# A change to a kernel

A Trainium2 kernel in raw Bass. Each change is traced through the code before it is run; then its result is given, and at the end why.

## The inputs

From the reference program:

~~~python
D_MODEL = 2048
BATCH = 1
SEQ = 256
DEPTH = 1
HEAD_DIM = 128
A_HEADS = 12
DILATED_PATTERNS = ((128, 1), (512, 4), (2048, 16))
B_HEADS = 8
M_HEADS = 4
M_HEAD_DIM = 256
MEM_LEN = 256
A_WIDTH = A_HEADS * HEAD_DIM
B_WIDTH = B_HEADS * HEAD_DIM
M_WIDTH = M_HEADS * M_HEAD_DIM
N_BRANCH = 3
BLK = 128
REL_BUCKETS = 32
REL_MAX_DIST = 2048
EPS = 1e-6
IN_WIDTHS = (A_WIDTH, A_WIDTH, A_WIDTH, A_WIDTH,
             B_WIDTH, B_WIDTH, B_WIDTH, B_WIDTH, B_HEADS,
             M_WIDTH, M_WIDTH, N_BRANCH * D_MODEL)
IN_COLS = 4 * A_WIDTH + 4 * B_WIDTH + B_HEADS + 2 * M_WIDTH + N_BRANCH * D_MODEL
kernel_name = "hybrid_gated_dilated_fox_memory_block"
_drawn_inputs = setup_inputs
def setup_inputs(seed: int = 0) -> dict:
    key = jax.random.key(seed)
    ks = jax.random.split(key, 20)
    f32 = jnp.float32
    def gain(k, shape):
        return 1.0 + 0.02 * jax.random.normal(k, shape, f32)
    return {
        "x": jax.random.normal(ks[0], (BATCH, SEQ, D_MODEL), f32),
        "mem": jax.random.normal(ks[1], (BATCH, MEM_LEN, D_MODEL), f32),
        "norm_g": gain(ks[2], (DEPTH, D_MODEL)),
        "mem_norm_g": gain(ks[3], (DEPTH, D_MODEL)),
        "w_in": jax.random.normal(ks[4], (DEPTH, D_MODEL, IN_COLS), f32) * D_MODEL ** -0.5,
        "b_forget": jnp.linspace(2.0, 6.0, B_HEADS, dtype=f32)[None]
                    + 0.1 * jax.random.normal(ks[5], (DEPTH, B_HEADS), f32),
        "b_gate": 0.02 * jax.random.normal(ks[6], (DEPTH, N_BRANCH, D_MODEL), f32),
        "rel_bias": 0.1 * jax.random.normal(ks[7], (REL_BUCKETS, A_HEADS), f32),
        "q_norm_a": gain(ks[8], (DEPTH, HEAD_DIM)),
        "k_norm_a": gain(ks[9], (DEPTH, HEAD_DIM)),
        "q_norm_b": gain(ks[10], (DEPTH, HEAD_DIM)),
        "k_norm_b": gain(ks[11], (DEPTH, HEAD_DIM)),
        "q_norm_m": gain(ks[12], (DEPTH, M_HEAD_DIM)),
        "k_norm_m": gain(ks[13], (DEPTH, M_HEAD_DIM)),
        "w_mem_kv": jax.random.normal(ks[14], (DEPTH, D_MODEL, 2 * M_WIDTH), f32) * D_MODEL ** -0.5,
        "w_proj_a": jax.random.normal(ks[15], (DEPTH, A_WIDTH, D_MODEL), f32) * A_WIDTH ** -0.5,
        "w_proj_b": jax.random.normal(ks[16], (DEPTH, B_WIDTH, D_MODEL), f32) * B_WIDTH ** -0.5,
        "w_proj_m": jax.random.normal(ks[17], (DEPTH, M_WIDTH, D_MODEL), f32) * M_WIDTH ** -0.5,
        "w_out": jax.random.normal(ks[18], (DEPTH, D_MODEL, D_MODEL), f32) * D_MODEL ** -0.5,
    }
def setup_inputs(seed=0):
    import zlib
    import numpy as np
    out = dict(_drawn_inputs(seed))
    spreads = {}
    factors = {'norm_g': 8.0,
     'mem_norm_g': 8.0,
     'b_gate': 8.0,
     'rel_bias': 8.0,
     'q_norm_a': 8.0,
     'k_norm_a': 8.0,
     'q_norm_b': 8.0,
     'k_norm_b': 8.0,
     'q_norm_m': 8.0,
     'k_norm_m': 8.0}
    for name, (base, spread) in spreads.items():
        noise = np.random.default_rng([zlib.crc32(name.encode()), seed]).standard_normal(out[name].shape)
        drawn = base * np.exp(spread * noise) if base else spread * noise
        out[name] = __import__('jax').numpy.asarray(drawn.astype(out[name].dtype))
    for name, factor in factors.items():
        out[name] = (out[name] * factor).astype(out[name].dtype)
    return out
~~~

## The kernel

This version passes the check below. Parts that the changes do not touch are left out, as marked.

~~~python
import math
import numpy as np
import concourse.bass as bass
from concourse import mybir
from concourse.alu_op_type import AluOpType as ALU
F32 = mybir.dt.float32
F32R = mybir.dt.float32r
ACT = mybir.ActivationFunctionType
AX = mybir.AxisListType
P = 128
D = 2048
S = 256
TT = S // P
KT = D // P
CW = 512
A_HEADS, B_HEADS, M_HEADS, HD, MD = 12, 8, 4, 128, 256
# ... lines 17 to 23 left out
LK = 4
X_COLS = (0, 256, 512, 1024, 1536, 2048)
U_X = (None, None, 1, 3, 5)
U_SUMX = ((4, 0, 1024), (6, 1024, 512), (7, 1536, 512)), ((3, 0, 1024), (5, 1024, 512), (7, 1536, 512))
UK = 2
RING = 4
CU = KT // UK
BODY_U = 4 * CU
PROJ_K = (MW // P, AW // P, BW // P)
MERGE_U = 3 * CU + sum(PROJ_K) // UK
M_GROUPS = MW // CW
A_GROUPS = AW // CW
B_GROUPS = BW // CW
AB_GROUPS = A_GROUPS + B_GROUPS
GROUPS = M_GROUPS + AB_GROUPS
# ... lines 39 to 51 stand in the diff
U_TURN = (15, 23)
U_SCALE = 22
U_BIAS = 28
# ... lines 55 to 57 left out
U_PROBT = 9
U_PCOPY = 14
# ... lines 60 to 71 left out
def fixed(n, value):
    return isinstance(n, int) and n == value
def hybrid_block(nc, x, mem, norm_g, mem_norm_g, w_in, b_forget, b_gate, rel_bias,
# ... lines 75 to 78 left out
    hT = [sb("hT_hi", [P, KT, S], F32R), sb("hT_lo", [P, KT, S], F32R)]
    mT = [sb("mT_hi", [P, KT, S], F32R), sb("mT_lo", [P, KT, S], F32R)]
    ozT = [sb("ozT_hi", [P, sum(PROJ_K), S], F32R), sb("ozT_lo", [P, sum(PROJ_K), S], F32R)]
    raw = sb("w_raw", [P, RING, LK, CW])
    whi = sb("w_hi", [P, RING, UK, CW], F32R)
    wlo = sb("w_lo", [P, RING, UK, CW], F32R)
    group = sb("group", [P, 8 * 1024])
    def part(at, n):
        return group[:, at:at + n]
# ... lines 88 to 92 left out
    probs = part(5120, 4 * SEG).rearrange("p (h c) -> p h c", h=4)
    probs_m = part(5120, 1024).rearrange("p (h t c) -> p h t c", h=2, t=TT)
    bias = part(5120 + 4 * SEG, 4 * SEG).rearrange("p (h c) -> p h c", h=4)
    squares32 = part(5120 + 4 * SEG, 1024)
# ... lines 97 to 109 stand in the diff
    res = [r.rearrange("p (t c) -> p t c", t=TT) for r in res]
    cst = sb("cst", [P, P + S + S])
    ident = cst[:, 0:P]
    tri = cst[:, P:P + S]
    causal = cst[:, P + S:P + 2 * S]
    oh = sb("oh", [33, SEG])
    rel = sb("rel", [33, A_HEADS])
    dvec = oh[0:A_HEADS, :]
    gains = sb("gains", [P, 8])
# ... lines 119 to 127 stand in the diff
    half = sb("half", [P, 8])
    gx = sb("gx", [P, KT])
    gm = sb("gm", [P, KT])
# ... lines 131 to 133 left out
    rsx = sb("rsx", [P, 4])
# ... lines 135 to 144 left out
    crow_dram = nc.dram_tensor("forget_sums", (B_HEADS, S), F32, kind="Internal").ap()
    bias_dram = nc.dram_tensor("bias_tiles", (AB_GROUPS, P, 4, SEG), F32, kind="Internal").ap()
    turn_dram = [nc.dram_tensor(f"turned_{n}", (P, 4, 256), F32, kind="Internal").ap() for n in ("q", "k", "oz")]
    prob_dram = {k: nc.dram_tensor("turned_probs_" + k, (P, 4, n * 32), F32, kind="Internal").ap()
                 for k, n in prob_blocks.items()}
# ... lines 150 to 159 stand in the diff
    hi_done, lo_done, unit_used = sem("hi_done"), sem("lo_done"), sem("unit_used")
# ... lines 161 to 167 stand in the diff
    m_turned, m_out, m_in = sem("m_turned"), sem("m_out"), sem("m_in")
    squares, sums, means, roots = sem("squares"), sem("sums"), sem("means"), sem("roots")
    turned, turn_out = sem("turned"), sem("turn_out")
    prob_turned, prob_out, prob_in = sem("prob_turned"), sem("prob_out"), sem("prob_in")
    qT_in, kT_in, q_scaled = sem("qT_in"), sem("kT_in"), sem("q_scaled")
    z_tanh, gains_set = sem("z_tanh"), sem("gains_set")
    bias_in, bias_out, forget_out = sem("bias_in"), sem("bias_out"), sem("forget_out")
    gb_in, gate_tanh = sem("gb_in"), sem("gate_tanh")
# ... lines 176 to 184 stand in the diff
    x_c = x.rearrange("b (t p) d -> (b p) t d", p=P)
    w_in_v = w_in.rearrange("l (k p) n -> (l p) k n", p=P)
# ... lines 187 to 191 left out
    def body_chunks(kind, b):
        if kind == "m":
            return [(w_in_v[:, :, M0:], b * CW), (w_kv_v, b * CW), (w_kv_v[:, :, MW:], b * CW),
                    (w_in_v[:, :, M0 + MW:], b * CW)]
# ... lines 196 to 214 stand in the diff
                    for k in range(0, tiles, LK):
                        slot = i % RING
                        if i >= RING:
# ... lines 218 to 237 stand in the diff
                        if before is None and i == 4:
                            mem_half(1)
                            sp.dma_start(cst[:, P:], consts[:, P:]).then_inc(cst_in, 16)
                        if beside is not None:
                            beside(i)
                        i += 1
            def spread(dram, tile, signal):
                for i in range(4):
                    rows = slice(32 * i, 32 * i + 32)
                    sp.dma_start(dram[:, i].rearrange("(j p) n -> p j n", j=4),
                                 tile[rows].rearrange("p (j n) -> p j n", j=4)).then_inc(signal, 16)
            def gather(tile, dram, signal):
                sp.dma_start(tile, dram.rearrange("p i n -> p (i n)")).then_inc(signal, 16)
            def turn_write(norm, w):
                sp.wait_ge(turned, norm + 1)
# ... lines 253 to 261 left out
            def prob_turn(kind, a, i):
                if i == L_PROBT:
                    sp.wait_ge(prob_turned, a + 1)
                    spread(prob_dram[kind], prob_squares[kind], prob_out)
                if i == L_PROBT + 1:
                    sp.wait_ge(prob_out, 64 * a + 64)
                    gather(prob_squares[kind], prob_dram[kind], prob_in)
# ... lines 269 to 306 left out
            def merge(n, first, u0, before):
                c = (n - first) * CW
                views = [(w_in_v[:, :, G0 + i * D:], KT) for i in (2, 0, 1)]
# ... lines 310 to 315 stand in the diff
                loads([(w[:, :, first * CW:], c, tiles) for w, tiles in views], u0, before, beside)
            m0 = GROUPS * BODY_U
            merge(0, 0, m0, 2 * CU)
            with sp.Fori(1, NCH) as n:
# ... lines 320 to 322 left out
        def _(pool):
            pool.memset(half[:], -0.5).then_inc(pre["half"], 1)
            pool.wait_ge(pre["half"], 1)
            pool.memset(rel[32:33, :], 1.0).then_inc(pre["rel"], 1)
            pool.wait_ge(pre["rel"], 1)
            pool.wait_ge(pre["meanx"], 1)
            pool.tensor_tensor(rsx[:, 0:2], msx[:, 0:2], half[:, 0:2], ALU.pow).then_inc(pre["rootx"], 1)
            for i in range(2 * M_GROUPS):
                pool.wait_ge(means, i + 1)
                pool.tensor_tensor(rs[:, 0:4], ms[:, 0:4], half[:, 0:4], ALU.pow).then_inc(roots, 1)
                if i == 0:
                    pool.wait_ge(pre["meanm"], 1)
                    pool.wait_ge(pre["rootx"], 1)
                    pool.tensor_tensor(rsx[:, 2:4], msx[:, 2:4], half[:, 0:2], ALU.pow).then_inc(pre["rootm"], 1)
            with pool.Fori(2 * M_GROUPS, 2 * GROUPS) as i:
                pool.wait_ge(means, i + 1)
                pool.tensor_tensor(rs[:], ms[:], half[:], ALU.pow).then_inc(roots, 1)
        @block.scalar
        def _(act):
# ... lines 342 to 349 stand in the diff
                    act.wait_ge(unit_used, u0 + s - RING + 1)
                elif not fixed(u0, 0):
# ... lines 352 to 359 stand in the diff
                for i, (g, w) in enumerate(((q_norm_a, 1), (k_norm_a, 1), (q_norm_b, 1), (k_norm_b, 1),
                                            (q_norm_m, 2), (k_norm_m, 2))):
                    col = i if w == 1 else 4 + 2 * (i - 4)
                    act.dma_start(gains[:, col:col + w], g.rearrange("l (h p) -> p (l h)", p=P))\
                       .then_inc(small_in, 16)
            act.dma_start(rel[0:32, :], rel_bias).then_inc(small_in, 16)
            act.dma_start(oh[:], onehot).then_inc(small_in, 16)
            act.dma_start(bf[:], b_forget.to_broadcast([P, B_HEADS])).then_inc(small_in, 16)
            def tokens_hi(j):
                act.wait_ge(pre["gx"], 1)
# ... lines 370 to 377 stand in the diff
                act.dma_start(bias_dram[g, :, :, d0:d0 + n].rearrange("p h c -> h p c"), src).then_inc(bias_out, 16)
            def beside_first(s):
                for i, (u, c0, n) in enumerate(U_SUMX[0]):
                    if s == u:
# ... lines 382 to 389 stand in the diff
                if s == 1:
                    with nc.allow_non_contiguous_dma(reason="eight columns, once"):
                        act.dma_start(wf[:], w_in_v[:, :, F0:F0 + B_HEADS]).then_inc(wf_in, 16)
                for r in range(2):
                    for j in range(4):
                        if s == 8 + 3 * r + j // 2:
                            act.wait_ge(pre["mTp"], 4 * r + j + 1)
                            for i in range(2):
                                k = 8 * r + 2 * j + i
                                o = act.activation(mT[0][:, k], side[j][:, i * S:(i + 1) * S], ACT.Copy,
                                                   scale=gm[:, k:k + 1])
                            o.then_inc(pre["mT_hi"], 1)
                if s == 9:
                    act.wait_ge(wf_in, 16)
                    act.activation(wf_hi, wf[:], ACT.Copy).then_inc(pre["wf_hi"], 1)
                if s == 17:
                    act.wait_ge(pre["vneg"], 1)
# ... lines 407 to 422 left out
                if s in U_CROW:
                    i = U_CROW.index(s)
                    act.wait_ge(*((turn_out, 64 * 2) if i else (pre["crow_out"], 16)))
                    rows = crow_dram[4 * i:4 * i + 4].rearrange("(o h) c -> o h c", o=1)
# ... lines 427 to 450 left out
            def scale_q(kind, g):
# ... lines 452 to 460 left out
                if kind == "m":
                    for i in range(2):
                        o = act.activation(blocks[:, i::2], landed[:, i::2], ACT.Copy,
                                           scale=gq[:, AB_GROUPS + i:AB_GROUPS + i + 1])
# ... lines 465 to 486 left out
            def split_oz(k0, a, t):
                act.wait_ge(oz_in, 16 * a + 16)
                act.wait_ge(pre["fb"], 1)
                dst = ozT[0][:, bass.ds(k0, 4), t * P:(t + 1) * P].rearrange("p b (i s) -> p b i s", i=4)
                act.activation(dst, oz_landed[:, t], ACT.Copy).then_inc(oz_hi, 1)
            def attention(kind, a, k0, s):
                if s in U_PROBS:
                    exps(kind, a, U_PROBS.index(s))
                if s in U_SPLIT:
                    split_oz(k0, a, U_SPLIT.index(s))
            def body(kind, g, b, lc, attn):
                u0 = g * BODY_U
# ... lines 499 to 539 left out
            def merged_split(n, t):
                act.wait_ge(m_in, 16 * n + 16)
                act.wait_ge(unit_used, M_GROUPS * BODY_U)
                dst = mT[0][:, bass.ds(4 * n, 4), t * P:(t + 1) * P].rearrange("p b (i s) -> p b i s", i=4)
# ... lines 544 to 579 left out
            u0 = m0 + NCH * MERGE_U
            act.wait_ge(chunk_taken, 2 * (4 * GROUPS + 6 * NCH - 1))
            for n in range(NCH):
                act.dma_start(res[n], x_c[:, :, n * CW:(n + 1) * CW]).then_inc(res_in, 16)
            for s in range(NCH * CU):
# ... lines 585 to 587 left out
                if s >= CU and s % CU == 5:
                    n = s // CU - 1
                    act.wait_ge(chunk_taken, 2 * (4 * GROUPS + 6 * NCH + n + 1))
                    act.dma_start(out_v[:, :, n * CW:(n + 1) * CW], res[n]).then_inc(out_sem, 16)
            for t in range(TT):
                act.wait_ge(chunk_taken, 2 * (4 * GROUPS + 6 * NCH + NCH - 1) + t + 1)
                act.dma_start(out_v[:, t, (NCH - 1) * CW:], res[NCH - 1][:, t]).then_inc(out_sem, 16)
            act.wait_ge(out_sem, 16 * (NCH + 1))
# ... lines 596 to 601 stand in the diff
            def chain(name, n, ins):
                ins.then_inc(pre[name], 1)
                dve.wait_ge(pre[name], n)
            def token_squares(i, c0, n):
                dve.wait_ge(pre["xT"], (c0 + n) // 256)
                xr = x_sb[:, 1, c0:c0 + n]
                dve.tensor_tensor_reduce(out=xr, in0=xr, in1=xr, scale=1.0, scalar=0.0, op0=ALU.mult,
# ... lines 609 to 618 stand in the diff
                heads, dim = (4, HD) if kind == "ab" else (2, MD)
                dve.wait_ge(squares, 2 * norm + 2)
# ... lines 621 to 625 left out
            def normalise(kind, norm, w, t):
# ... lines 627 to 632 left out
                dve.scalar_tensor_tensor(qn[:, t].rearrange("p (h d) -> p h d", d=dim),
                                         acc[w][t][:].rearrange("p (h d) -> p h d", d=dim), rsx[:, x:x + 1], r,
                                         ALU.mult, ALU.mult).then_inc(chunk_taken, 1)
# ... lines 636 to 651 left out
            def logits(kind, a, step):
                dve.wait_ge(scores_done, 2 * a + step + 1)
# ... lines 654 to 658 left out
                dve.wait_ge(pv_done, 2 * a)
                dve.wait_ge(oz_out, 64 * a)
                dve.memset(spare[:, step:step + 1], 0.0)
                for h in (2 * step, 2 * step + 1):
                    for i, c0, n in ((2 * h, 0, 2 * P), (2 * h + 1, 2 * P, P)):
                        o = dve.tensor_tensor_reduce(out=probs[:, h, c0:c0 + n], in0=side[h][:, c0:c0 + n],
                                                     in1=bias[:, h, c0:c0 + n], scale=1.0, scalar=3e38,
                                                     op0=ALU.add, op1=ALU.min, accum_out=rmin[:, i:i + 1])
                o.then_inc(logits_done, 1)
            def turn_probs(kind, a):
# ... lines 669 to 674 stand in the diff
                dve.wait_ge(prob_in, 16 * a + 16)
# ... lines 676 to 689 stand in the diff
                dve.reciprocal(inv[:, 0:n], den[:, 0:n]).then_inc(inv_done, 1)
                dve.wait_ge(inv_done, a + 1)
# ... lines 692 to 695 left out
            def gate_output(kind, a, step):
                dve.wait_ge(pv_done, 2 * a + step + 1)
                dve.wait_ge(rden_done, a + 1)
                dve.wait_ge(chunk_taken, 8 * a + 8)
                for j in range(2):
                    for t in range(TT):
                        if kind == "m":
                            if j:
                                continue
                            i, c0, n, ps = 2 * step + t, step * MD, MD, side[step][:, t * MD:(t + 1) * MD]
                        else:
                            h = 2 * step + j
                            i, c0, n = 2 * h + 1 - t, h * HD, HD
# ... lines 709 to 717 left out
                              silz.rearrange("p t (b j s) -> p (t b) j s", b=4, j=4)).then_inc(oz_turned, 1)
            def split_oz(k0, a, t):
# ... lines 720 to 735 stand in the diff
                if s == U_OZT:
                    turn_oz(a)
                if s in U_SPLIT:
                    split_oz(k0, a, U_SPLIT.index(s))
            def forget_bias(i):
# ... lines 741 to 745 left out
                o.then_inc(pre["fbias"], 1)
                dve.wait_ge(pre["fbias"], 2 * i + 1)
# ... lines 748 to 751 left out
                o.then_inc(pre["fbias"], 1)
            def beside_first(s):
# ... lines 754 to 756 left out
                if s == 8:
                    dve.wait_ge(pre["sumx0"], 3)
                    dve.wait_ge(pre["sumx1"], 3)
                    dve.reduce_sum(ssx[:, 0:2], sqx[:], AX.X).then_inc(pre["sumx"], 1)
                    dve.wait_ge(pre["sumx"], 1)
                    dve.tensor_scalar(msx[:, 0:2], ssx[:, 0:2], 1.0 / D, EPS, ALU.mult, ALU.add)\
                       .then_inc(pre["meanx"], 1)
                    dve.wait_ge(small_in, 16 * 9)
                    for i in range(AB_GROUPS):
                        c = 0 if i < A_GROUPS else 2
                        dve.scalar_tensor_tensor(gq[:, i:i + 1], gains[:, c:c + 1], -HD ** -0.5,
# ... lines 768 to 774 stand in the diff
                if s == 13:
                    dve.wait_ge(pre["rootx"], 1)
                    dve.tensor_scalar(hrx[:], rsx[:, 0:2], 0.5, None, ALU.mult).then_inc(pre["halfx"], 1)
                if s == 9:
                    dve.wait_ge(pre["wf_hi"], 1)
                    dve.tensor_tensor(wf_lo, wf[:], wf_hi.bitcast(F32), ALU.subtract).then_inc(pre["wf_lo"], 1)
                for r in range(2):
                    for j in range(4):
                        if s == 8 + 3 * r + j // 2:
                            dve.wait_ge(pre["mT_hi"], 4 * r + j + 1)
                            for i in range(2):
                                k = 8 * r + 2 * j + i
                                o = dve.scalar_tensor_tensor(mT[1][:, k], side[j][:, i * S:(i + 1) * S],
                                                             gm[:, k:k + 1], mT[0][:, k].bitcast(F32),
                                                             ALU.mult, ALU.subtract)
# ... lines 790 to 801 stand in the diff
                if s == 18:
                    dve.wait_ge(pre["e"], 1)
                    dve.tensor_scalar(ls[4][:], ls[3][:], 1.0, None, ALU.add).then_inc(pre["u"], 1)
                if s == 20:
                    dve.wait_ge(pre["ln"], 1)
                    chain("log1p", 1, dve.tensor_scalar(ls[1][:], ls[4][:], -1.0, None, ALU.add))
                    chain("log1p", 2, dve.tensor_tensor(ls[2][:], ls[3][:], ls[1][:], ALU.subtract))
                    chain("log1p", 3, dve.reciprocal(ls[6][:], ls[4][:]))
                    chain("log1p", 4, dve.tensor_tensor(ls[1][:], ls[2][:], ls[6][:], ALU.mult))
                    chain("log1p", 5, dve.tensor_tensor(ls[2][:], ls[1][:], ls[5][:], ALU.add))
                    chain("log1p", 6, dve.tensor_scalar(ls[6][:], ls[0][:], 0.0, None, ALU.min))
                    chain("log1p", 7, dve.tensor_tensor(ls[7][:], ls[6][:], ls[2][:], ALU.subtract))
                    dve.tensor_copy(ls[3][:], ls[7][:]).then_inc(pre["lf"], 1)
                if s == 23:
                    dve.wait_ge(pre["ccol"], 1)
                    dve.tensor_copy(ccol[:].rearrange("p t h -> p (t h)"), side[0][:, 0:TT * B_HEADS])\
                       .then_inc(pre["ccol_sb"], 1)
                    dve.tensor_copy(cT, side[1][0:B_HEADS, 0:S]).then_inc(pre["crow_sb"], 1)
# ... lines 820 to 825 left out
            def body(kind, g, attn, b=None):
                u0 = g * BODY_U
# ... lines 828 to 862 left out
            dve.tensor_copy(gm[:], acc[0][1][:, KT:2 * KT]).then_inc(pre["gx"], 1)
# ... lines 864 to 869 left out
            c0 = 4 * GROUPS
# ... lines 871 to 883 left out
            def merged_split(n, t):
                dve.wait_ge(m_hi, 2 * n + t + 1)
                hi, lo = (o[:, bass.ds(4 * n, 4), t * P:(t + 1) * P].rearrange("p b (i s) -> p b i s", i=4) for o in mT)
                dve.tensor_tensor(lo, oz_landed[:, t], hi.bitcast(F32), ALU.subtract).then_inc(m_lo, 1)
            def last_split(n, bank):
                dve.wait_ge(m_hi, 2 * n + bank + 1)
                tiles = slice(4 * n + 2 * bank, 4 * n + 2 * bank + 2)
                dve.tensor_tensor(mT[1][:, tiles], side[bank][:].rearrange("p (k s) -> p k s", k=2),
                                  mT[0][:, tiles].bitcast(F32), ALU.subtract).then_inc(m_lo, 1)
            def merge(n, attn):
                u0, c = m0 + n * MERGE_U, c0 + 6 * n
                for s in range(MERGE_U):
                    lo(u0, s)
                    if attn:
# ... lines 898 to 904 stand in the diff
                        if s == U_MERGEDT:
                            turn_merged(n - 1)
                        if s in U_MERGED_SPLIT:
                            merged_split(n - 1, U_MERGED_SPLIT.index(s))
                    for i in range(3):
                        for t in range(TT):
                            if s == 8 * i + 10 + t:
                                dve.wait_ge(unit_used, u0 + (i + 1) * CU)
                                dve.wait_ge(gb_in, 48 * n + 48)
                                if attn:
                                    dve.wait_ge(scores_done if i < 2 else pv_done, 2 * GROUPS)
# ... lines 916 to 939 left out
            u0 = m0 + NCH * MERGE_U
# ... lines 941 to 960 left out
        def _(pe):
            def passes(s, x_pair, k, j, t, banks, first, last):
                tok = slice(t * P, (t + 1) * P)
                hi, lo = x_pair[0][:, k + j, tok], x_pair[1][:, k + j, tok]
                pe.matmul(banks[t][:], hi, whi[:, s % RING, j], start=first and j == 0, stop=False)
# ... lines 966 to 973 stand in the diff
                        o = passes(s, x_pair, k, j, t, banks, first, last)
                o.then_inc(unit_used, 1)
            def chunk_free(c):
                pe.wait_ge(chunk_taken, 2 * c - 2)
            def transposes(banks, src, done):
                for blk in range(4):
                    for t in range(TT):
                        c0 = (blk % 2) * S + t * P
# ... lines 982 to 984 left out
            def scores(kind, a, step):
                pe.wait_ge(q_scaled, a + 1)
                pe.wait_ge(kT_in, 16 * a + 16)
                if fixed(a, 0):
                    pe.wait_ge(pre["crow_sb"], 1)
                else:
                    pe.wait_ge(oz_done, 2 * a)
                if kind == "m":
                    for t in range(TT):
                        for i in range(2):
                            o = pe.matmul(side[step][:, t * S:(t + 1) * S], qT[:, t, 2 * step + i],
                                          kT[:, :, 2 * step + i], start=i == 0, stop=i == 1)
                else:
                    for h in (2 * step, 2 * step + 1):
# ... lines 999 to 1016 stand in the diff
                bank = side[step]
                if kind == "m":
# ... lines 1019 to 1022 left out
                else:
                    for j in range(2):
                        h = 2 * step + j
                        cols = slice(h * HD, (h + 1) * HD)
                        pe.matmul(bank[:, j * S + P:(j + 1) * S], probs[:, h, 0:P], v_sb[:, 0, cols],
                                  start=True, stop=False)
                        pe.matmul(bank[:, j * S + P:(j + 1) * S], probs[:, h, P:2 * P], v_sb[:, 1, cols],
                                  start=False, stop=True)
# ... lines 1031 to 1042 stand in the diff
            def tokens_T(b):
                pe.wait_ge(x_in[b], 16)
                for j in range(X_COLS[b] // 256, X_COLS[b + 1] // 256):
                    if j >= 6:
                        pe.wait_ge(pre["x_lo"], 2 * (j - 5))
# ... lines 1048 to 1055 stand in the diff
                    pe.transpose(acc[0][0][:, 0:P], ident, ident)
            pe.wait_ge(ident_in, 16)
            keep_clock(4)
# ... lines 1059 to 1068 stand in the diff
                if s in (7, 10):
                    r = (7, 10).index(s)
                    pe.wait_ge(mem_in[r], 16)
                    pe.wait_ge(*((pre["mT_lo"], 4) if r else (pre["x_lo"], KT)))
                    for k in range(8 * r, 8 * r + 8):
                        bank = side[(k % 8) // 2]
                        for t in range(TT):
                            c0 = (k % 2) * S + t * P
                            o = pe.transpose(bank[:, c0:c0 + P], mem_sb[:, t, k * P:(k + 1) * P], ident)
                        if k % 2:
                            o.then_inc(pre["mTp"], 1)
                if s == 12:
# ... lines 1081 to 1090 stand in the diff
                    pe.wait_ge(pre["rel"], 1)
                    pe.matmul(side[2][0:A_HEADS, 0:SEG], rel[:], oh[:], start=True, stop=True)\
                      .then_inc(pre["dvec"], 1)
# ... lines 1094 to 1101 stand in the diff
                    pe.wait_ge(cst_in, 16)
                    pe.wait_ge(pre["lf"], 1)
                    pe.matmul(side[0][:, 0:B_HEADS], tri[:, 0:P], ls[7][:, 0], start=True, stop=True)
# ... lines 1105 to 1107 left out
                    pe.matmul(side[1][0:B_HEADS, P:S], ls[7][:, 1], tri[:, 0:P], start=False, stop=True)\
                      .then_inc(pre["ccol"], 1)
            def body(kind, g, attn):
                u0 = g * BODY_U
# ... lines 1112 to 1131 left out
            c0 = 4 * GROUPS
            def merge(n, attn):
                u0, c = m0 + n * MERGE_U, c0 + 6 * n
                s = 0
                chunks = [(hT, 0, KT)] * 3 + [(ozT, OZ_M, PROJ_K[0]), (ozT, OZ_A, PROJ_K[1]), (ozT, OZ_B, PROJ_K[2])]
                for w, (pair, k0, tiles) in enumerate(chunks):
# ... lines 1138 to 1144 stand in the diff
                        s += 1
            merge(0, ("ab", GROUPS - 1, OZ_A + 4 * (AB_GROUPS - 1)))
            with pe.Fori(1, NCH) as n:
                merge(n, None)
            u0, c = m0 + NCH * MERGE_U, c0 + 6 * NCH
# ... lines 1150 to 1201 left out
~~~

## The check

Each version is built for the chip and then run in the instruction-level simulator with its race detector on. The run must end, and the outputs must be finite and agree with the reference within bounds. A version can fail by a data race, a semaphore race, a deadlock, NaN or inf, wrong values, a read of memory that it has not written, or a refusal by the build. The simulator fills memory that was never written with NaN and refuses most reads of bytes that still belong to an earlier tile.

## Change 1, to the kernel above

~~~diff
--- before.py
+++ after.py
@@ -39,13 +39,11 @@
 NCH = D // CW
 OZ_M, OZ_A, OZ_B = 0, PROJ_K[0], PROJ_K[0] + PROJ_K[1]
 SEG = 3 * P
-S_SCORES = (0, 1)
-S_PROBT = (9, 10)
+S_SCORES = 1
 S_PV = 14
 U_Z = (2, 3)
 U_LOGITS = (3, 5)
 U_PROBS = (4, 6)
-U_COPY = (12, 13)
 U_OZ = (17, 18)
 U_SQ = (10, 18)
 U_NORM = (13, 21)
@@ -97,13 +95,16 @@
     prob_blocks = {"m": 4 * TT, "ab": 4 * 3}
     prob_flat = {k: part(5120, n * P) for k, n in prob_blocks.items()}
     prob_squares = {k: part(5120 + 4 * SEG, n * P) for k, n in prob_blocks.items()}
+    prob_blocks["last"], prob_flat["last"], prob_squares["last"] = 4 * 3, prob_flat["ab"], part(0, 4 * SEG)
     oz_squares = part(5120, 1024)
     oz_landed = part(3 * 1024, 1024).rearrange("p (i t b s) -> p t b i s", i=4, t=TT, b=4)
+    gx_rows, gm_rows = part(0, P)[0:KT], part(P, P)[0:KT]
+    x_sb = part(2 * D, 2 * D).rearrange("p (t d) -> p t d", t=TT)
     mem_sb = part(0, 2 * D).rearrange("p (t c) -> p t c", t=TT)
     waste = part(3 * D, D)
-    fbT = part(5120, S)[0:B_HEADS]
+    fbT = part(5120, S)[0:2 * B_HEADS]
     cT = part(5120, S)[0:B_HEADS]
-    gates = [part(1024 * i, 1024).rearrange("p (t c) -> p t c", t=TT) for i in range(3)]
+    gates = [part(at, 1024).rearrange("p (t c) -> p t c", t=TT) for at in (4096, 1024, 2048)]
     merged, product = silz, qn
     gate_b = part(5120 + 4 * SEG, 3 * CW).rearrange("p (i c) -> p i c", i=3)
     res = [part(0, 1024), part(1024, 1024), part(5120, 1024), part(5120 + 4 * SEG, 1024)]
@@ -119,9 +120,8 @@
     gq = sb("gq", [P, AB_GROUPS + 2])
     gcur = sb("gcur", [P, 1])
     wf = sb("wf", [P, KT, B_HEADS])
-    gx_rows, gm_rows = part(0, P)[0:KT], part(P, P)[0:KT]
-    x_sb = part(2 * D, 2 * D).rearrange("p (t d) -> p t d", t=TT)
-    wf_hi, wf_lo = (o[:, 0, 0:KT * B_HEADS].rearrange("p (k h) -> p k h", k=KT) for o in ozT)
+    wf_both = ozT[0][:, 0, 0:KT * 2 * B_HEADS].rearrange("p (k h) -> p k h", k=KT)
+    wf_hi, wf_lo = wf_both[:, :, 0:B_HEADS], wf_both[:, :, B_HEADS:]
     bf = sb("bf", [P, B_HEADS])
     ls = [sb(f"ls{i}", [P, TT, B_HEADS]) for i in range(8)]
     ccol = sb("ccol", [P, TT, B_HEADS])
@@ -150,10 +150,12 @@
     acc = [[nc.alloc_psum_tensor(f"acc{c}{t}", [P, CW], F32) for t in range(TT)] for c in range(2)]
     side = [nc.alloc_psum_tensor(f"side{i}", [P, CW], F32) for i in range(4)]
     x_banks = side + acc[1] + side[0:2]
+    def x_bank(k):
+        return (acc[1][0] if k == 1 else x_banks[k // 2])[:, k % 2 * S:k % 2 * S + S]
     sem = nc.alloc_semaphore
     load_in = [sem(f"load_in{i}") for i in range(RING)]
     x_in = [sem(f"x_in{i}") for i in range(len(U_X))]
-    first_half_in = [sem(f"first_half_in{i}") for i in range(2)]
+    first_tile_in, first_half_in = [sem(f"first_tile_in{i}") for i in range(UK)], sem("first_half_in")
     g_in, mem_in = sem("g_in"), [sem(f"mem_in{i}") for i in range(2)]
     ident_in, cst_in = sem("ident_in"), sem("cst_in")
     small_in, wf_in = sem("small_in"), sem("wf_in")
@@ -161,7 +163,7 @@
     tail_done = sem("tail_done")
     chunk_taken = sem("chunk_taken")
     scores_done, logits_done, probs_done = sem("scores_done"), sem("logits_done"), sem("probs_done")
-    probT_done, probT_copied, pv_done = sem("probT_done"), sem("probT_copied"), sem("pv_done")
+    probT_copied, pv_done = sem("probT_copied"), sem("pv_done")
     inv_done, rden_done, oz_done = sem("inv_done"), sem("rden_done"), sem("oz_done")
     oz_turned, oz_out, oz_in = sem("oz_turned"), sem("oz_out"), sem("oz_in")
     oz_hi, oz_lo = sem("oz_hi"), sem("oz_lo")
@@ -176,9 +178,9 @@
     mixed, mergedT_done, m_hi, m_lo = sem("mixed"), sem("mergedT_done"), sem("m_hi"), sem("m_lo")
     res_in, out_sem = sem("res_in"), sem("out_sem")
     pre = {n: sem("pre_" + n) for n in (
-        "half rel gains gxT gx sumx0 sumx1 sumx meanx rootx halfx xT x_hi x_lo wf_hi wf_lo dvec dvec_sb dvec_out "
+        "half rel gains gxT gx sumx0 sumx1 sumx meanx rootx halfx xT x_hi x_lo wf_hi wf_lo dvec dvec_sb dvec_out w_hi w_lo "
         "summ meanm rootm mTp mT_hi mT_lo "
-        "fbT fbT_sb fb v0 v1 vneg e u ln log1p lf ccol ccol_sb crow_sb crow_out crow_in0 crow_in1 fbias").split()}
+        "fbT fbT_sb fb vb v0 v1 vneg e u ln log1p lf ccol ccol_sb crow_sb crow_out crow_in0 crow_in1 fbias").split()}
     x_v = x.rearrange("b (t p) d -> (b p) t d", p=P)
     mem_v = mem.rearrange("b (t p) d -> (b p) t d", p=P)
     out_v = out.rearrange("b (t p) d -> (b p) t d", p=P)
@@ -196,19 +198,21 @@
         if kind == "a":
             return [(w_in_v[:, :, i * AW:], b * CW) for i in range(4)]
         return [(w_in_v[:, :, B0 + i * BW - A_GROUPS * CW:], b * CW) for i in range(4)]
+    def x_cols(b):
+        return slice(X_COLS[b], X_COLS[b + 1])
     block = nc.Block()
     with block as block:
         @block.sync
         def _(sp):
             sp.dma_start(ident, consts[:, 0:P]).then_inc(ident_in, 16)
+            sp.dma_start(gx_rows, norm_g.rearrange("l (k p) -> (l k) p", p=P)).then_inc(g_in, 16)
             def load(view, col, k, slot):
                 sp.dma_start(raw[:, slot], view[:, k:k + LK, bass.ds(col, CW)]).then_inc(load_in[slot], 16)
             def mem_half(i):
                 cols = slice(i * D // 2, (i + 1) * D // 2)
                 sp.dma_start(mem_sb[:, :, cols], mem_v[:, :, cols]).then_inc(mem_in[i], 16)
-            def x_block(b):
-                cols = slice(X_COLS[b], X_COLS[b + 1])
-                sp.dma_start(x_sb[:, :, cols], x_v[:, :, cols]).then_inc(x_in[b], 16)
+            def sp_x(b):
+                sp.dma_start(x_sb[:, :, x_cols(b)], x_v[:, :, x_cols(b)]).then_inc(x_in[b], 16)
             def loads(chunks, u0, before, beside=None):
                 i = 0
                 for view, col, tiles in chunks:
@@ -218,20 +222,22 @@
                             sp.wait_ge(lo_done, u0 + 2 * (i - RING) + 2)
                         elif before is not None:
                             sp.wait_ge(lo_done, u0 + 2 * (last_use(slot, before) - before) + 2)
-                        if before is None and i < 2:
-                            for b in range(2):
-                                tiles_b = slice(UK * b, UK * b + UK)
-                                sp.dma_start(raw[:, slot, tiles_b], view[:, k:k + LK][:, tiles_b, bass.ds(col, CW)])\
-                                  .then_inc((first_half_in[i], load_in[slot])[b], 16)
-                                if i == 0 and b == 0:
-                                    x_block(0)
-                                    x_block(1)
-                                elif b:
-                                    x_block(i + 2)
+                        if before is None and i == 0:
+                            for j in range(UK):
+                                sp.dma_start(raw[:, 0, j], view[:, j, bass.ds(col, CW)]).then_inc(first_tile_in[j], 16)
+                            sp_x(1)
+                            sp.dma_start(raw[:, 0, UK:], view[:, UK:LK, bass.ds(col, CW)]).then_inc(load_in[0], 16)
+                            sp_x(2)
+                        elif before is None and i == 1:
+                            sp.dma_start(raw[:, 1, 0:UK], view[:, k:k + UK, bass.ds(col, CW)])\
+                              .then_inc(first_half_in, 16)
+                            sp.dma_start(raw[:, 1, UK:], view[:, k + UK:k + LK, bass.ds(col, CW)])\
+                              .then_inc(load_in[1], 16)
+                            sp_x(3)
                         else:
                             load(view, col, k, slot)
                         if before is None and i == 2:
-                            x_block(4)
+                            sp_x(4)
                         if before is None and i == 3:
                             sp.wait_ge(pre["gx"], 1)
                             mem_half(0)
@@ -310,6 +316,7 @@
                 views += [(w_pm, PROJ_K[0]), (w_pa, PROJ_K[1]), (w_pb, PROJ_K[2])]
                 def beside(i):
                     if fixed(n, 0):
+                        prob_turn("last", GROUPS - 1, i)
                         oz_turn(GROUPS - 1, i)
                     else:
                         merged_turn(n - 1, i)
@@ -342,8 +349,14 @@
             def hi(u0, s, lc, before=BODY_U):
                 ld = s // 2
                 slot = ld % RING
-                if fixed(u0, 0) and s in (0, 2):
-                    act.wait_ge(first_half_in[s // 2], 16)
+                if fixed(u0, 0) and s == 0:
+                    for j in range(UK):
+                        act.wait_ge(first_tile_in[j], 16)
+                        act.activation(whi[:, 0, j], raw[:, 0, j], ACT.Copy)\
+                           .then_inc(hi_done if j else pre["w_hi"], 1)
+                    return
+                if fixed(u0, 0) and s == 2:
+                    act.wait_ge(first_half_in, 16)
                 else:
                     act.wait_ge(load_in[slot], 16 * lc[slot] + 16 * (ld // RING + 1))
                 if s >= RING:
@@ -352,8 +365,8 @@
                     act.wait_ge(unit_used, u0 + last_use(s, before) - before + 1)
                 act.activation(whi[:, s % RING], raw[:, slot, UK * (s % 2):UK * (s % 2) + UK], ACT.Copy)\
                    .then_inc(hi_done, 1)
-            for rows, g in ((gx_rows, norm_g), (gm_rows, mem_norm_g)):
-                act.dma_start(rows, g.rearrange("l (k p) -> (l k) p", p=P)).then_inc(g_in, 16)
+            act.dma_start(x_sb[:, :, x_cols(0)], x_v[:, :, x_cols(0)]).then_inc(x_in[0], 16)
+            act.dma_start(gm_rows, mem_norm_g.rearrange("l (k p) -> (l k) p", p=P)).then_inc(g_in, 16)
             act.wait_ge(pre["half"], 1)
             act.activation(spare[:, 0:1], half[:, 0:1], ACT.Tanh)
             with nc.allow_non_contiguous_dma(reason="vectors of a few hundred words, once"):
@@ -370,8 +383,8 @@
                 act.wait_ge(pre["xT"], j + 1)
                 for i in range(2):
                     k = 2 * j + i
-                    o = act.activation(hT[0][:, k], x_banks[j][:, i * S:(i + 1) * S], ACT.Copy, scale=gx[:, k:k + 1])
-                o.then_inc(pre["x_hi"], 1)
+                    act.activation(hT[0][:, k], x_bank(k), ACT.Copy, scale=gx[:, k:k + 1])\
+                       .then_inc(pre["x_hi"], 1)
             def gather_bias(g, piece):
                 c0, n, d0 = ((0, 2 * P, 0), (P, P, 2 * P))[piece]
                 src = bass.AP(rel_dram.tensor, g * 4 * SEG + P - 1 + c0, [[SEG, 4], [-1, P], [1, n]])
@@ -382,8 +395,8 @@
                         act.wait_ge(pre["xT"], (c0 + n) // 256)
                         xr = x_sb[:, 0, c0:c0 + n]
                         act.activation(xr, xr, ACT.Square, accum_out=sqx[:, 0, i:i + 1]).then_inc(pre["sumx0"], 1)
-                if s in (12, 13):
-                    t = s - 12
+                if s in (13, 14):
+                    t = s - 13
                     act.wait_ge(*(pre["summ"], t) if t else (pre["sumx1"], 3))
                     act.activation(waste, mem_sb[:, t], ACT.Square, accum_out=ssx[:, 2 + t:3 + t])\
                        .then_inc(pre["summ"], 1)
@@ -596,6 +609,12 @@
         @block.vector
         def _(dve):
             def lo(u0, s):
+                if fixed(u0, 0) and s == 0:
+                    for j in range(UK):
+                        dve.wait_ge(*((hi_done, 1) if j else (pre["w_hi"], 1)))
+                        dve.tensor_tensor(wlo[:, 0, j], raw[:, 0, j], whi[:, 0, j].bitcast(F32), ALU.subtract)\
+                           .then_inc(lo_done if j else pre["w_lo"], 1)
+                    return
                 dve.wait_ge(hi_done, u0 + s + 1)
                 dve.tensor_tensor(wlo[:, s % RING], raw[:, (s // 2) % RING, UK * (s % 2):UK * (s % 2) + UK],
                                   whi[:, s % RING].bitcast(F32), ALU.subtract).then_inc(lo_done, 1)
@@ -609,10 +628,10 @@
                                          op1=ALU.add, accum_out=sqx[:, 1, i:i + 1]).then_inc(pre["sumx1"], 1)
             def tokens_lo(j):
                 dve.wait_ge(pre["gx"], 1)
-                dve.wait_ge(pre["x_hi"], j + 1)
                 for i in range(2):
                     k = 2 * j + i
-                    dve.scalar_tensor_tensor(hT[1][:, k], x_banks[j][:, i * S:(i + 1) * S], gx[:, k:k + 1],
+                    dve.wait_ge(pre["x_hi"], k + 1)
+                    dve.scalar_tensor_tensor(hT[1][:, k], x_bank(k), gx[:, k:k + 1],
                                              hT[0][:, k].bitcast(F32), ALU.mult, ALU.subtract)\
                        .then_inc(pre["x_lo"], 1)
             def norm_sums(g, norm, kind):
@@ -669,6 +688,8 @@
                 dve.wait_ge(probs_done, 2 * a + 2)
                 if fixed(a, 0):
                     dve.wait_ge(forget_out, 16 * B_GROUPS)
+                elif fixed(a, GROUPS - 1):
+                    dve.wait_ge(scores_done, 2 * GROUPS)
                 dve.transpose(prob_squares[kind].rearrange("p (j n s) -> p n j s", j=4, s=32),
                               prob_flat[kind].rearrange("p (n j s) -> p n j s", j=4, s=32)).then_inc(prob_turned, 1)
             def order_probs(kind, a):
@@ -676,14 +697,6 @@
                 dve.tensor_copy(prob_flat[kind].rearrange("p (n i s) -> p n i s", i=4, s=32),
                                 prob_squares[kind].rearrange("p (i n s) -> p n i s", i=4, s=32))\
                    .then_inc(probT_copied, 2)
-            def copy_probT(kind, a, step):
-                dve.wait_ge(probT_done, step + 1)
-                if kind == "m":
-                    o = dve.tensor_copy(probs_m[:, step].rearrange("p t c -> p (t c)"), side[step][:])
-                else:
-                    for h in (2 * step, 2 * step + 1):
-                        o = dve.tensor_copy(probs[:, h], side[h][:, 0:SEG])
-                o.then_inc(probT_copied, 1)
             def half_inverse(kind, a):
                 n = 8 if kind == "ab" else 4
                 dve.wait_ge(probs_done, 2 * a + 2)
@@ -720,16 +733,13 @@
                 dve.wait_ge(oz_hi, 2 * a + t + 1)
                 hi, lo = (o[:, bass.ds(k0, 4), t * P:(t + 1) * P].rearrange("p b (i s) -> p b i s", i=4) for o in ozT)
                 dve.tensor_tensor(lo, oz_landed[:, t], hi.bitcast(F32), ALU.subtract).then_inc(oz_lo, 1)
-            def attention(kind, a, k0, s, last=False):
+            def attention(kind, a, k0, s):
                 if s in U_LOGITS:
                     logits(kind, a, U_LOGITS.index(s))
-                if s == U_PROBT and not last:
-                    turn_probs(kind, a)
-                if s == U_PCOPY and not last:
-                    order_probs(kind, a)
-                if s in U_COPY and last:
-                    copy_probT(kind, a, U_COPY.index(s))
-                if s == U_COPY[1] + 1:
+                if s == U_PROBT:
+                    turn_probs("last" if fixed(a, GROUPS - 1) else kind, a)
+                if s == U_PCOPY:
+                    order_probs("last" if fixed(a, GROUPS - 1) else kind, a)
                     half_inverse(kind, a)
                 if s in U_OZ:
                     gate_output(kind, a, U_OZ.index(s))
@@ -768,7 +778,7 @@
                                                  gains[:, c + 1:c + 2], ALU.mult, ALU.mult)
                     dve.scalar_tensor_tensor(gq[:, AB_GROUPS:], gains[:, 4:6], -MD ** -0.5, gains[:, 6:8],
                                              ALU.mult, ALU.mult).then_inc(pre["gains"], 1)
-                if s == 14:
+                if s == 15:
                     dve.wait_ge(pre["summ"], TT)
                     dve.tensor_scalar(msx[:, 2:4], ssx[:, 2:4], 1.0 / D, EPS, ALU.mult, ALU.add)\
                        .then_inc(pre["meanm"], 1)
@@ -790,12 +800,17 @@
                             o.then_inc(pre["mT_lo"], 1)
                 if s == 14:
                     dve.wait_ge(pre["fbT"], 1)
-                    dve.tensor_copy(fbT, side[0][0:B_HEADS, 0:S]).then_inc(pre["fbT_sb"], 1)
+                    dve.tensor_copy(fbT, side[0][0:2 * B_HEADS, 0:S]).then_inc(pre["fbT_sb"], 1)
                 if s == 16:
                     dve.wait_ge(pre["fb"], 1)
+                    both = side[1][:, 0:TT * 2 * B_HEADS].rearrange("p (t w h) -> p t w h", t=TT, w=2)
                     for t in range(TT):
-                        o = dve.scalar_tensor_tensor(ls[0][:, t], side[1][:, t * B_HEADS:(t + 1) * B_HEADS],
-                                                     rsx[:, t:t + 1], bf[:], ALU.mult, ALU.add)
+                        o = dve.scalar_tensor_tensor(ls[1][:, t], both[:, t, 1], rsx[:, t:t + 1], bf[:],
+                                                     ALU.mult, ALU.add)
+                    chain("vb", 1, o)
+                    for t in range(TT):
+                        o = dve.scalar_tensor_tensor(ls[0][:, t], both[:, t, 0], rsx[:, t:t + 1], ls[1][:, t],
+                                                     ALU.mult, ALU.add)
                     chain("v0", 1, o)
                     chain("v1", 1, dve.tensor_scalar(ls[1][:], ls[0][:], -1.0, None, ALU.mult))
                     dve.tensor_tensor(ls[2][:], ls[0][:], ls[1][:], ALU.min).then_inc(pre["vneg"], 1)
@@ -898,7 +913,7 @@
                         for t in range(TT):
                             if s == U_Z[t] + 1:
                                 silu(attn[1], t)
-                        attention(*attn, s, last=True)
+                        attention(*attn, s)
                     else:
                         if s in (2, 3):
                             mix_last(n - 1, s - 2, c - 1)
@@ -966,8 +981,13 @@
                 pe.matmul(banks[t][:], hi, wlo[:, s % RING, j], start=False, stop=False)
                 return pe.matmul(banks[t][:], lo, whi[:, s % RING, j], start=False, stop=last and j == UK - 1)
             def unit(u0, s, x_pair, k, banks, first, last):
-                pe.wait_ge(lo_done, u0 + s + 1)
+                if not fixed(u0 + s if isinstance(u0, int) else u0, 0):
+                    pe.wait_ge(lo_done, u0 + s + 1)
                 for j in range(UK):
+                    if isinstance(u0, int) and u0 + s == 0:
+                        if j:
+                            tokens_T(1)
+                        pe.wait_ge(*((lo_done, 1) if j else (pre["w_lo"], 1)))
                     if isinstance(u0, int) and u0 + s < CU:
                         pe.wait_ge(pre["x_lo"], k + j + 1)
                     for t in range(TT):
@@ -999,18 +1019,6 @@
                         pe.matmul(side[h][:, 0:S], qT[:, 1, h], kT[:, :, h], start=True, stop=True)
                         o = pe.matmul(side[h][:, S:SEG], qT[:, 0, h], kT[:, 0, h], start=True, stop=True)
                 o.then_inc(scores_done, 1)
-            def probT(kind, a, step):
-                pe.wait_ge(probs_done, 2 * a + step + 1)
-                if kind == "m":
-                    for t in range(TT):
-                        for k in range(TT):
-                            c0 = (2 * t + k) * P
-                            o = pe.transpose(side[step][:, c0:c0 + P], probs_m[:, step, t, k * P:(k + 1) * P], ident)
-                else:
-                    for h in (2 * step, 2 * step + 1):
-                        for c0 in range(0, SEG, P):
-                            o = pe.transpose(side[h][:, c0:c0 + P], probs[:, h, c0:c0 + P], ident)
-                o.then_inc(probT_done, 1)
             def pv(kind, a, step):
                 pe.wait_ge(probT_copied, 2 * a + step + 1)
                 pe.wait_ge(chunk_taken, 8 * a + 6)
@@ -1031,12 +1039,10 @@
                         o = pe.matmul(bank[:, j * S:j * S + P], probs[:, h, 2 * P:], v_sb[:, 0, cols],
                                       start=True, stop=True)
                 o.then_inc(pv_done, 1)
-            def attention(kind, a, k0, s, last=False):
-                for step in range(2):
-                    if s == S_SCORES[step]:
-                        scores(kind, a, step)
-                    if s == S_PROBT[step] and last:
-                        probT(kind, a, step)
+            def attention(kind, a, k0, s):
+                if s == S_SCORES:
+                    scores(kind, a, 0)
+                    scores(kind, a, 1)
                 if s == S_PV:
                     pv(kind, a, 0)
                     pv(kind, a, 1)
@@ -1048,8 +1054,7 @@
                     for i in range(2):
                         for t in range(TT):
                             k = 2 * j + i
-                            c0 = i * S + t * P
-                            o = pe.transpose(x_banks[j][:, c0:c0 + P], x_sb[:, t, k * P:(k + 1) * P], ident)
+                            o = pe.transpose(x_bank(k)[:, t * P:t * P + P], x_sb[:, t, k * P:(k + 1) * P], ident)
                     o.then_inc(pre["xT"], 1)
             def keep_clock(n):
                 for _ in range(n):
@@ -1059,10 +1064,9 @@
             pe.wait_ge(g_in, 32)
             pe.transpose(acc[0][1][:, 0:KT], gx_rows, ident[0:KT, 0:KT])
             pe.transpose(acc[0][1][:, KT:2 * KT], gm_rows, ident[0:KT, 0:KT]).then_inc(pre["gxT"], 1)
-            for b in range(2):
-                keep_clock((8, 4)[b])
-                tokens_T(b)
-            keep_clock(8)
+            keep_clock(4)
+            tokens_T(0)
+            keep_clock(10)
             def beside_first(s):
                 if s in U_X:
                     tokens_T(U_X.index(s))
@@ -1081,10 +1085,10 @@
                     pe.wait_ge(pre["mT_lo"], 8)
                     pe.wait_ge(pre["wf_lo"], 1)
                     for k in range(KT):
-                        dst = side[0][0:B_HEADS, 0:S]
-                        pe.matmul(dst, wf_hi[:, k], hT[0][:, k], start=k == 0, stop=False)
-                        pe.matmul(dst, wf_hi[:, k], hT[1][:, k], start=False, stop=False)
-                        o = pe.matmul(dst, wf_lo[:, k], hT[0][:, k], start=False, stop=k == KT - 1)
+                        pe.matmul(side[0][0:2 * B_HEADS, 0:S], wf_both[:, k], hT[0][:, k], start=k == 0, stop=False,
+                                  skip_group_check=True)
+                        o = pe.matmul(side[0][0:B_HEADS, 0:S], wf_hi[:, k], hT[1][:, k], start=False,
+                                      stop=k == KT - 1, skip_group_check=True)
                     o.then_inc(pre["fbT"], 1)
                 if s == 13:
                     pe.wait_ge(small_in, 16 * 9)
@@ -1094,8 +1098,8 @@
                 if s == 15:
                     pe.wait_ge(pre["fbT_sb"], 1)
                     for t in range(TT):
-                        o = pe.transpose(side[1][:, t * B_HEADS:(t + 1) * B_HEADS], fbT[:, t * P:(t + 1) * P],
-                                         ident[0:B_HEADS, 0:B_HEADS])
+                        o = pe.transpose(side[1][:, 2 * t * B_HEADS:2 * (t + 1) * B_HEADS],
+                                         fbT[:, t * P:(t + 1) * P], ident[0:2 * B_HEADS, 0:2 * B_HEADS])
                     o.then_inc(pre["fb"], 1)
                     pe.wait_ge(pre["dvec_sb"], 1)
                 if s == 22:
@@ -1138,7 +1142,7 @@
                     chunk_free(c + w)
                     for k in range(0, tiles, UK):
                         if attn:
-                            attention(*attn, s, last=True)
+                            attention(*attn, s)
                             if w >= 3 and k == 0:
                                 pe.wait_ge(oz_lo, 2 * (M_GROUPS, M_GROUPS + A_GROUPS, GROUPS)[w - 3])
                         unit(u0, s, pair, k0 + k, acc[w % 2], k == 0, k == tiles - UK)
~~~

### Trace

1. Hunks in order.
   - Constants: `S_SCORES` becomes one unit; `S_PROBT` and `U_COPY` go.
   - Group area: `prob_*["last"]` is added, with squares at words 0..1535. `gates[0]` moves from 0 to 4096. `fbT` becomes 16 rows. `gx_rows`, `gm_rows` and `x_sb` move up with the same addresses.
   - `wf_both` replaces two weight tiles in `ozT`.
   - `x_bank(k)` is added, and k=1 moves to `acc[1][0]`. Semaphores added: `first_tile_in`, `first_half_in`, `w_hi`, `w_lo`, `vb`; `probT_done` goes.
   - SP: first loads are split, and merge 0 calls `prob_turn("last")`.
   - ACT: split `hi` at s=0, x block 0 and mem gains issued here, `x_hi` per tile, memory squares at s=13,14.
   - DVE: split `lo`, `tokens_lo` per tile, turn and order for the last group, `meanm` at 15, forget logits from hi and lo.
   - PE: split waits in `unit`, `probT` removed, forget matmuls 3 to 2 per k, `tokens_T(1)` inside unit 0.

2. First weight unit. SP loads tiles 0 and 1 on `first_tile_in[0]` and `[1]`, and tiles 2,3 on `load_in[0]`. ACT s=0 waits 16 on each tile semaphore; s=1 waits `load_in[0]` >= 16, met by the single remaining increment. s=2 uses `first_half_in`, and s=3 uses `load_in[1]` >= 16. For s=0 `hi_done` and `lo_done` still rise once, at j=1, so later counts such as `u0 + s + 1` hold. Slot 0 is refilled after `lo_done` >= 2, which DVE posts after both subtractions. Counts close.

3. PE waits. At u0+s=0 the first wait is skipped, then j=0 waits `w_lo` 1 and `x_lo` 1, and j=1 waits `lo_done` 1 and `x_lo` 2. For a symbolic u0, `fixed(u0, 0)` is false, so the old wait stays.

4. Can `tokens_T(1)` inside unit 0 make a cycle? `xT` = 2 now follows the j=0 matmuls, which need `w_lo`, hence ACT's `hi` at s=0. If ACT executed `tokens_hi(1)` before `hi(0,0)`, that would lock. The calls that place `tokens_hi` and `tokens_lo` stand in left-out lines. Printed definitions alone show no cycle: `hi(0,0)` needs only DMAs, and `tokens_T(0)` needs `x_in[0]`, issued on ACT before any of its waits. Not decidable further.

5. x banks. k=0 is `side[0]` 0..255; k=1 is `acc[1][0]` 256..511; k=2,3 are `side[1]`; k=8,9 are `acc[1][0]`. Does j=4 overwrite k=1 too soon? `U_X[3]` = 3, and PE passed `x_lo` >= 2 in unit 0 and >= 6 in unit 2. For j=6,7 the waits `x_lo` >= 2 and 4 remain, covering `side[0]` and `side[1]`. Chunk 1 first writes `acc[1]` at s=8, after `x_lo` 16 in s=7. The overwrites are ordered.

6. Reads of one bank. Formerly DVE waited `x_hi` >= j+1, posted after both ACT copies. Now it waits k+1: DVE reads `side[1]` for k=2 once `x_hi` = 3, while ACT may be reading k=3 from the same `side[1]`, all partitions. Nothing orders those two. The Trainium skill (PSUM) counts ScalarE-read with VectorE-read in one bank and quadrant as a collision on silicon. k=0 and k=1 are in separate banks; pairs from j=1 on are not. Both accesses are reads, so no byte race arises; a checker of conflicting accesses needs a write, but one that treats a bank conflict as such would report it. This is the leading open risk.

7. Gains. `g_in` gets 16 from SP and 16 from ACT; PE waits 32, which needs both in full. `mem_half(0)` over `gx_rows` still waits `pre["gx"]`. `keep_clock` touches only `acc[0][0]`, and unit 0 follows `x_lo`, which follows `gx`, whose copy reads `acc[0][1]`.

8. Forget projection. `wf_both` needs 16*16 = 256 words, exactly one row of S=256. Columns 0..7 of each k are hi, 8..15 lo. Matmul one writes rows 0..15: hi*hT_hi above, lo*hT_hi below. Matmul two adds hi*hT_lo to rows 0..7 with `start=False`; the bits were set by the k=0 start over the quadrant, so it accumulates. The three old products all remain, split over two row sets. `skip_group_check=True` is set on both matmuls.

9. Transpose of `fbT` [16,128] with a 16x16 identity gives [128,16] at columns 16t. The view `(t w h)` reads w=0 as hi and w=1 as lo. `ls[1]` = lo*rsx + bf, chain `vb`, then `ls[0]` = hi*rsx + `ls[1]`, chain `v0`, then `ls[1]` is rewritten. The sum equals the old value. Each instruction has one PSUM tensor input, which is legal. `split_oz` waits `pre["fb"]` before reusing `ozT`.

10. `fbT` at 5120 overlaps `x_sb[:,0]` columns 1024..1279. ACT squared them in place; DVE waited `sumx0` >= 3 at s=8 before its s=14 write. Closed.

11. Memory squares at s=13,14 read 0..4095 and write `waste` 6144..8191. The first waits `sumx1` 3. DVE's `summ` wait moves from 14 to 15, the unit of `U_TURN[0]`. Whether `beside_first(15)` precedes the turn, and where the turn writes, is left out. Pool's `rootm` waits `meanm` after `roots` 1, needing nothing later, so no cycle.

12. Last group's probabilities. The dictionary entry is added before `prob_dram` is built, so a DRAM tensor of (P,4,384) exists, matching 1536 words. DVE at s=9 waits `probs_done` and `scores_done` >= 2*GROUPS, so any q or k tile under 0..1535 has been consumed. SP waits `prob_turned` >= GROUPS, `prob_out` >= 64*GROUPS; DVE waits `prob_in` >= 16*GROUPS. Each earlier group adds 1, 64, 16. `probT_copied` rises by 2, so `pv` is met at s=14. No body reaches a = GROUPS-1 with this key, so kinds agree.

13. Removed `probT` and `copy_probT` carried `probs_done` and `probT_done`; `turn_probs` has the first, and `prob_in` replaces the second. `half_inverse` was at 13+1 = 14 and stays at 14. Both score steps at s=1 still precede logits at 3.

14. Gates. `gates[1]` at 1024..2047 overlaps the new squares, but DVE writes it at s=18, after ordering at s=14 and an `inv_done` wait on the same engine. `gates[0]` is written at s=10,11 at 4096. Is that `silz`, live until s=19, or `qn`? The view lines are left out. `qn` is written at s=13 of group 0 while `mem_sb` (0..4095) is still being squared, which points to 4096 for `qn` and 3072 for `silz`, where `oz_landed` lies. With `product = qn`, `gates[0]` must be consumed before the first product; the mix lines are left out.

15. Weighing: no certain fault stands in printed lines. Arithmetic, counts and weight layout close. The riskiest access is DVE reading `side[1]` beside ACT after `dve.wait_ge(pre["x_hi"], k + 1)`; read beside read leaves values and bytes ordered. The hidden call order and gate alias are lesser doubts. The forecast is a pass, with a bank conflict as the likeliest alternative.

Verdict before the run: it passes the check (chance of passing: 62 in 100).

### Result

The version failed with a data race.

~~~text
PsumBankConflict: PSUM bank conflict (core 0): DVE READ(side1) and the earlier Activation READ(side1) both use PSUM bank 5, partitions 0-31, and nothing orders them: the earlier instruction is Activation instruction #18 and engine DVE is only synchronized with Activation instructions through #17.
Prior Instruction I-909 : ACT Activation out=[dt.float32r@hT_hi_set+768:[[4096, 128], [1, 256]]] in=[dt.float32@side1_set+256:[[512, 128], [1, 256]], 0, dt.float32@gx_set+3:[[16, 128], [1, 1]], 0] func=ActivationFunctionType.Copy  update:S[pre_x_hi]++1
Current Instruction I-2245 : DVE TensorScalarPtr wait:S[pre_x_hi]>=3 out=[dt.float32r@hT_lo_set+512:[[4096, 128], [1, 256]]] in=[dt.float32@side1_set:[[512, 128], [1, 256]], dt.float32@gx_set+2:[[16, 128], [1, 1]], dt.float32@hT_hi_set+512:[[4096, 128], [1, 256]]] op0=AluOpType.mult reverse0=False op1=AluOpType.subtract reverse1=False apply_transpose=False is_tensor_scalar_addr=False is_scalar_tensor_tensor=True is_tensor_tensor_scan=False negate_second_output=False  update:S[pre_x_lo]++1
~~~

## Trying a fix

Step 6 found it: DVE waits `pre_x_hi` >= 3 and reads `side1` for k=2, while Activation I-909 reads `side1_set+256` for k=3. The wait must cover both readers wherever a pair shares a bank, every j above 0; only tiles 0 and 1 have separate banks.

~~~diff
--- before.py
+++ after.py
@@ -631,5 +631,5 @@
                 for i in range(2):
                     k = 2 * j + i
-                    dve.wait_ge(pre["x_hi"], k + 1)
+                    dve.wait_ge(pre["x_hi"], 2 * j + 2 if j else k + 1)
                     dve.scalar_tensor_tensor(hT[1][:, k], x_bank(k), gx[:, k:k + 1],
                                              hT[0][:, k].bitcast(F32), ALU.mult, ALU.subtract)\
~~~

For each j above 0, DVE now reads the shared bank only after `x_hi` reaches 2*j+2, which ACT posts after its second copy. Tiles 0 and 1 keep the early start in separate banks. ACT's copies wait for no `x_lo` of their own pair, so no cycle is added, and `x_lo` still rises once per tile. The remaining risk is a hidden fault in the moved memory squares, `gates[0]` or the last group's turn, whose surroundings are left out. Chance of passing: 68 in 100.

The patched version passed the check.

The run confirms that ordering each shared pair's two reads removes the conflict; the patched version was not run on a chip. The patch cures the fault and adds no needless order: for j above 0 the first tile waits for both copies, while the second tile's wait stays as it was. It gives up the per-tile handoff there and keeps it for j=0. No printed line shows another place to mend.

## Why change 1 failed

Two engines may not use one PSUM bank and quadrant unordered, two reads included; the Trainium skill's PSUM page states this. Before the change `o.then_inc(pre["x_hi"], 1)` stood after both copies, and DVE waited for `j + 1`.

On a chip, the skill measured ScalarE-read against VectorE-read in one bank and quadrant raising `PSUM_COLLISION` with wrong data. This kernel was not run there, but overlap is likely, since ACT's k=3 copy follows directly.

The trace in hindsight. Step 6 found the exact pair of reads and said that nothing orders them. It named a check for bank conflicts as a possibility, yet it weighed the finding down with "Both accesses are reads, so no byte race arises". Its clause "a checker of conflicting accesses needs a write" does not hold for PSUM banks: the skill page that it cites counts reads against reads, and the check reported this pair.

Step 15 repeated the error: "read beside read leaves values and bytes ordered" contradicts the measured wrong data of colliding readers. "No certain fault stands in printed lines" is false too, since the printed waits and copies show the missing order.

Step 14's placing of `qn` and `silz` is an inference, not shown by printed lines. Step 9's "equals the old value" holds only up to rounding, because the additions are regrouped. Step 1 lists `first_half_in` as an added semaphore, but it was there before as a list of two and only becomes a single one. The bank reuse in step 5 recounts correctly. The doubts left in steps 4, 11 and 14 are not reported as faults, and the patched version passed with those lines unchanged.

To carry over. When a handoff of PSUM tiles from one engine to another is split into smaller pieces, check whether the first engine's next piece shares the PSUM bank and quadrant with the one just released. Unordered accesses by two engines there are already a conflict, even when both are reads.
